# A change to a kernel

A Trainium2 kernel in Tile. Each change is traced through the code before it is run; then its result is given, and at the end why.

## The inputs

From the reference program:

~~~python
D_MODEL = 1024
BATCH = 1
SEQ = 512
DEPTH = 2
N_BRANCHES = 4
BRANCH_WIDTH = D_MODEL // N_BRANCHES
DIFF_HEADS = 4
DIFF_V_DIM = BRANCH_WIDTH // DIFF_HEADS
DIFF_QK_DIM = DIFF_V_DIM // 2
Q_BLOCK = 128
POOL_WINDOWS = (2, 4, 8, 16)
POOL_GROUP_WIDTH = BRANCH_WIDTH // 4
SCONV_WIDTH = 3
DELTA_HEADS = 4
DELTA_DK = BRANCH_WIDTH // DELTA_HEADS
DELTA_DV = BRANCH_WIDTH // DELTA_HEADS
DELTA_CONV_WIDTH = 5
DELTA_CHUNK = 64
D_FF = 2816
N_EXPERTS = 8
TOP_K = 2
D_FF_EXPERT = 2816
MOE_BLOCK = 128
N_ADA = 6
EPS = 1e-6
IN_SPLITS = (
    DIFF_HEADS * DIFF_QK_DIM, DIFF_HEADS * DIFF_QK_DIM,
    DIFF_HEADS * DIFF_QK_DIM, DIFF_HEADS * DIFF_QK_DIM,
    DIFF_HEADS * DIFF_V_DIM,
    BRANCH_WIDTH,
    BRANCH_WIDTH, BRANCH_WIDTH, BRANCH_WIDTH,
    DELTA_HEADS * DELTA_DK, DELTA_HEADS * DELTA_DK,
    DELTA_HEADS * DELTA_DV, DELTA_HEADS * DELTA_DV,
    2 * DELTA_HEADS, 2 * DELTA_HEADS,
)
IN_COLS = sum(IN_SPLITS)
F32 = jnp.float32
~~~

The reference program's inputs, by name, type and shape:

~~~text
x: float32 [1, 512, 1024]
c: float32 [1, 1024]
ada_w: float32 [2, 1024, 6144]
ada_b: float32 [2, 6144]
norm_mix_pre: float32 [2, 1024]
norm_mix_post: float32 [2, 1024]
norm_ffn_pre: float32 [2, 1024]
norm_ffn_post: float32 [2, 1024]
w_in: float32 [2, 1024, 2832]
diff_lambda: float32 [2, 4, 32]
diff_subln: float32 [2, 64]
pool_w: float32 [2, 4, 64, 64]
pool_scale: float32 [2, 256]
sconv_w: float32 [2, 3, 256]
delta_conv_w: float32 [2, 5, 768]
delta_a_log: float32 [2, 2, 4]
delta_dt_bias: float32 [2, 2, 4]
delta_norm: float32 [2, 64]
w_branch: float32 [2, 4, 256, 1024]
w_merge: float32 [2, 4, 1024, 1024]
b_merge: float32 [2, 4, 1024]
w_o: float32 [2, 1024, 1024]
ffn_w_gate: float32 [1, 1024, 2816]
ffn_w_up: float32 [1, 1024, 2816]
ffn_w_down: float32 [1, 2816, 1024]
router_w: float32 [1, 1024, 8]
router_b: float32 [1, 8]
moe_w_gate: float32 [1, 8, 1024, 2816]
moe_w_up: float32 [1, 8, 1024, 2816]
moe_w_down: float32 [1, 8, 2816, 1024]
~~~

## The kernel

This version passes the check below. Parts that the changes do not touch are left out, as marked.

~~~python
import math
from contextlib import ExitStack
import numpy as np
import concourse.bass as bass
import concourse.tile as tile
from concourse import mybir
FT = mybir.dt.float32
FR = mybir.dt.float32r
I32 = mybir.dt.int32
AF = mybir.ActivationFunctionType
OP = mybir.AluOpType
AX = mybir.AxisListType
PS = bass.MemoryType.PSUM
P = 128
T = 512
D = 1024
KT = D // P
NL = 2
F = 2816
NF = F // P
NE = 8
EPS = 1e-6
SLOPES = [2.0 ** (-2.0 * (h + 1)) for h in range(4)]
LINIT = [0.8 - 0.6 * math.exp(-0.3 * l) for l in range(NL)]
QSCALE = 32 ** -0.5
CAPS = [208, 192, 192, 192, 160, 128, 64, 64]
MOST = [2 * T // max(2, r + 1) for r in range(NE)]
# ... lines 28 to 34 stand in the diff
             ("cb", 1024), ("dz", 2560), ("q", 0), ("k", 256), ("va", 512)]
NWIN = len(WIN_ORDER)
WQ = 8
HS = [slice(0, T // 2), slice(T // 2, T)]
V_OFF = {}
_n = 0
for _name, _w in [("c", KT), ("ada_b", NL * 6 * KT), ("mix_pre", NL * KT), ("mix_post", NL * KT),
                  ("ffn_pre", NL * KT), ("ffn_post", NL * KT), ("b_merge", NL * 4 * KT), ("pool_scale", NL * 2),
                  ("sconv_w", NL * 2 * 3), ("dconv_w", NL * 6 * 5), ("subln", NL), ("dnorm", NL),
                  ("a_log", NL * 8), ("dt_bias", NL * 8), ("lam", NL * 128), ("router_b", NE)]:
    V_OFF[_name] = _n
    _n += _w
NV = _n
WB = 1280
HB = T // 2
FILL_G = 2
FILL_S = 3
FILL_A = 1
MRAW = 8
# ... lines 54 to 60 stand in the diff
FILL_T = 2
PARTS = ((0, 6), (6, 11))
KEEP = 3
FILL_B = 6
FILL_R = 2
FILL_F = 4
WAIT0 = (2, 3, 2, 3)
WAIT1 = (2, 3, 2, 3)
WAIT3 = (2, 3, 2, 3)
WAIT2 = (4, 5, 4, 5)
SUM_AT = 0
CST = [("ident", 128), ("ones", 128), ("tri", 128), ("neg", 128), ("edge", 32), ("bd2", 2), ("tok", 4), ("em8", 8),
       ("e8", 8)]
MCST = [("b1", 8), ("cap8", 8), ("wr", NW), ("wb", NW), ("e16", NW), ("lt16", NW * NW)]
NCST, NMCST = (sum(w for _, w in c) for c in (CST, MCST))
C_AT = {n: (c is MCST, sum(w for _, w in c[:i]), w) for c in (CST, MCST) for i, (n, w) in enumerate(c)}
def shape_constants():
# ... lines 78 to 83 left out
    put("ident", np.eye(P))
# ... lines 85 to 91 left out
    for half in range(2):
        for t in range(2):
            w = (2, 4, 8, 16)[2 * t + half]
            tt = np.concatenate([np.arange(8), np.arange(T - 8, T)])
            lo = np.clip(tt - w // 2, 0, T)
            hi = np.clip(tt + w // 2, 0, T)
            edge[64 * half:64 * half + 64, t] = w / (hi - lo)
# ... lines 99 to 103 left out
    put("b1", np.tile(np.array(BASE)[None] + 1, (P, 1)))
    put("cap8", np.tile(np.array(CAPS)[None], (P, 1)))
    pad = NW - len(WINDOWS)
    put("wr", np.tile(np.array([w[0] for w in WINDOWS] + [NE] * pad)[None], (P, 1)))
# ... lines 108 to 121 left out
def lay(inp):
# ... lines 123 to 175 left out
    gu = np.stack([g, u], 5)
# ... lines 177 to 180 left out
class Enc:
    def __init__(self, ctx, tc, a, out):
# ... lines 183 to 187 left out
        self.ps = self.es_ps.enter_context(tc.tile_pool(name="psum", bufs=1, space=PS))
        self.small = pool("small", 4)
        self.vec = self.cp.tile([P, NV], FT, name="vec")
        nc.sync.dma_start(self.vec, a["vec"])
        self.xp = pool("xp", 1)
        self.x = None
        self.cst = self.cp.tile([P, NCST], FT, name="cst")
        self.ident = self.C("ident")
# ... lines 196 to 201 left out
        self.pinned, self.last = False, {}
# ... lines 203 to 216 left out
    def chunk(self, src, width, keep=None):
# ... lines 218 to 238 left out
    def split(self, src, hname, lname, pool, bufs=None, shape=None):
# ... lines 240 to 243 left out
        self.nc.vector.tensor_tensor(l, src, h, op=OP.subtract)
# ... lines 245 to 248 left out
    def mm3(self, out, W, X, start, stop):
        t = self.nc.tensor
        t.matmul(out, W[0], X[0], start=start, stop=False)
        t.matmul(out, W[0], X[1], start=False, stop=False)
        self.last_mm = t.matmul(out, W[1], X[0], start=False, stop=stop).ins
# ... lines 254 to 270 left out
        self.acc = [self.bp.tile([P, T], FT, name="bt", bufs=2) for _ in range(2)]
        self.ht, self.sq = [self.bp.tile([P, T], FT, name="bo", bufs=2) for _ in range(2)]
# ... lines 273 to 281 left out
    def g_rstd(self, acc, scale, eps, wait=(2, 3)):
        nc = self.nc
        for _ in range(wait[0]):
# ... lines 285 to 293 left out
        for _ in range(wait[1]):
            yield
        R = self.pt()
# ... lines 297 to 302 left out
    def load_x(self, src, pool=None):
# ... lines 304 to 308 left out
    def g_pre(self, hv, acc, a, b, wait=(2, 3)):
        nc, s = self.nc, HS[hv]
        R = yield from self.g_rstd(acc, 1.0 / D, EPS, wait)
# ... lines 312 to 327 left out
    def g_post(self, hv, epsmul, to=None, nxt=None, wait=(2, 3, 2, 3)):
        nc, s = self.nc, HS[hv]
        R = yield from self.g_rstd(self.acc[0][:, s], 1.0 / D, EPS * epsmul, wait[:2])
# ... lines 331 to 340 left out
        if nxt:
            yield from self.g_pre(hv, acc, *nxt, wait[2:])
# ... lines 343 to 350 left out
    def g_proj(self, W, X=None):
        X = X or self.h
# ... lines 353 to 366 left out
    def proj(self, W, X=None):
        return self.drain(self.g_proj(W, X))
    def proj_half(self, W, hv):
        p = [self.mm(), self.mm()]
        for k in range(KT):
            X = [x[:, HS[hv]] for x in self.h[k]]
# ... lines 373 to 378 left out
        for _ in range(n):
# ... lines 380 to 385 left out
    def mark(self, ins):
        self.last[ins.ins.engine] = ins.ins
# ... lines 388 to 390 left out
    def set_fill(self, *gens, then=(), beside=(), every=3, after=0):
        assert self.filler is None
        side = (x for g in beside for x in g)
        self.ahead = True
        def run():
            for g in gens:
                yield from g
            self.ahead = False
            n = 0
            for g in then:
                for _ in g:
                    n += 1
                    if n % every == 0 and n >= after:
                        next(side, 0)
                    yield 1
            for _ in side:
                yield 1
        self.filler = run()
# ... lines 409 to 414 left out
    def g_bg(self, l):
# ... lines 416 to 457 left out
        pg = self.pt()
# ... lines 459 to 465 left out
        G, E, EK, EL = (sm(n) for n in ("G", "E", "EK", "EL"))
# ... lines 467 to 475 left out
    def g_conv(self, l, name, nz):
        nc = self.nc
        self.z[name] = z = []
        W = self.win(l, name)
# ... lines 480 to 567 left out
    def delta_mats(self, di):
# ... lines 569 to 599 left out
        R = dp.tile([P, 8, 2, 2, 64], FT, name="KQ").rearrange("p c a b t -> p (c a b) t")
# ... lines 601 to 637 left out
    def delta_group(self, g):
# ... lines 639 to 643 left out
        R, Mt = dl["R"], dl["Mt"]
# ... lines 645 to 654 left out
        nc.scalar.activation(Q, p, AF.Copy, scale=-1.0)
# ... lines 656 to 674 left out
        for si in range(2):
            s_ = 2 * g + si
            pair = slice(0, 4, 3) if si == 0 else slice(1, 3)
# ... lines 678 to 693 left out
            po = four()
# ... lines 695 to 724 left out
            sq = self.tmp.tile([P, 8, 64], FT, name="bt", bufs=2)
# ... lines 726 to 735 left out
        o = [self.tmp.tile([P, T], FT, name="bo", bufs=2) for _ in range(2)]
# ... lines 737 to 751 left out
    def g_dz(self, l):
        if l == 0:
            W = self.win(l, "dz")
            for m, p in enumerate((yield from self.g_proj(W))):
                self.dz_tile(m, slice(0, T), p, self.tmp.tile([P, T], FT, name="bt", bufs=2))
    def g_pool(self, l):
        nc = self.nc
        W = self.win(l, "pin")
# ... lines 760 to 796 left out
            o = self.tmp.tile([P, T], FT, name="bo", bufs=2)
# ... lines 798 to 800 left out
    def g_sconv(self, l):
        nc = self.nc
        pads = []
        W = self.win(l, "cc")
# ... lines 805 to 809 left out
        W = self.win(l, "cx")
# ... lines 811 to 821 left out
        W = self.win(l, "cb")
# ... lines 823 to 829 left out
    def start(self):
        nc, ap = self.nc, self.atp
        def sq(k):
            t = self.bp.tile([P, T], FT, name="bo", bufs=2)
# ... lines 834 to 836 left out
        a = self.bp.tile([P, T], FT, name="bt", bufs=2)
# ... lines 838 to 848 left out
        R = self.pt()
# ... lines 850 to 853 left out
        A = self.cp.tile([P, KT], FT, name="sc01")
        pq, pk = [[self.mm() for _ in range(2)] for _ in range(2)]
        pv = [self.pt() for _ in range(2)]
        for q in range(4):
# ... lines 858 to 883 left out
            for kk in range(2):
                k = 2 * q + kk
                t = self.bp.tile([P, T], FT, name="bo", bufs=2)
# ... lines 887 to 891 left out
                st, sp = k == 0, k == KT - 1
# ... lines 893 to 900 left out
    def attn_in(self, l):
# ... lines 902 to 938 left out
                t = self.bp.tile([P, T], FT, name="bo", bufs=2)
# ... lines 940 to 945 left out
        else:
            for name in ("q", "k", "dz"):
                qk(name, 0)
            W = self.win(l, "va")
# ... lines 950 to 970 left out
    def attention(self, l):
# ... lines 972 to 977 left out
        for pr in range(2):
            AT = []
            for hh in range(2):
# ... lines 981 to 983 left out
                at = ap.tile([P, 4, T], FT, name=f"AT{hh}", bufs=1)
                AT.append(at)
                hs = slice(32 * h, 32 * h + 32)
                for qb in range(4):
                    qs = slice(qb * P, qb * P + P)
                    ex, sm = [], self.small.tile([P, 2], FT, name="asum")
# ... lines 990 to 1020 left out
            sq = self.tmp.tile([P, T], FT, name="bt", bufs=2)
# ... lines 1022 to 1031 left out
            rb = self.tmp.tile([P, T], FT, name="bt", bufs=2).rearrange("p (a b c) -> p a b c", a=4, b=2)
# ... lines 1033 to 1036 left out
            oo = self.tmp.tile([P, T], FT, name="bo", bufs=2)
            nc.vector.scalar_tensor_tensor(oo, o, g, pR, op0=OP.mult, op1=OP.mult)
            self.oa.append(self.osplit(oo, 0, pr))
    def g_merge(self, l, i, o, first):
# ... lines 1041 to 1045 left out
        for j in range(4):
            W = self.chunk(self.a["w_gb"][(l * 4 + i) * 4 + j], 256)
            for mm, p in enumerate((yield from self.g_proj(W[:KT]))):
# ... lines 1049 to 1059 left out
                if first:
                    self.mg.append(self.xp.tile([P, T], FT, name=f"x{m}", bufs=1))
                    nc.vector.scalar_tensor_tensor(self.mg[m], th, 1.0, pb, op0=OP.add, op1=OP.mult)
                else:
                    t = self.tmp.tile([P, T], FT, name="bt", bufs=2)
                    nc.vector.scalar_tensor_tensor(t, th, 1.0, pb, op0=OP.add, op1=OP.mult)
                    nc.gpsimd.tensor_tensor(self.mg[m], self.mg[m], t, op=OP.add)
    def mixer(self, l, ada, late, to):
        nc, tc = self.nc, self.tc
        self.lay = l
        with ExitStack() as es:
            self.op = es.enter_context(tc.tile_pool(name=f"op{l}", bufs=1))
            self.tmp = self.bp
            with ExitStack() as es2:
# ... lines 1074 to 1085 left out
                self.set_fill(*[part[c] for c in FILL_ORD],
                              then=[self.g_merge(l, 0, self.oa, True), self.g_pool_out(l), self.g_oc(), self.g_merge(l, 1, self.ob, False),
                                    self.g_merge(l, 2, self.oc, False), self.g_merge(l, 3, None, False)],
                              beside=ad, every=ADA_E, after=ADA_AT)
                self.attention(l)
                self.end_gens()
            with ExitStack() as es2:
                self.dp = es2.enter_context(tc.tile_pool(name=f"dp{l}", bufs=1))
                with tc.tile_pool(name=f"dt{l}", bufs=1) as self.di:
                    self.delta_tm(l)
                with tc.tile_pool(name=f"dj{l}", bufs=1) as self.di:
                    self.delta_kq(l)
                self.dq = es2.enter_context(tc.tile_pool(name=f"dq{l}", bufs=1))
                with tc.tile_pool(name=f"dk{l}", bufs=1) as di:
                    self.delta_mats(di)
                with tc.tile_pool(name=f"dg{l}", bufs=1) as self.dg:
# ... lines 1102 to 1115 left out
            if l == NL - 1:
                with tc.tile_pool(name="hr", bufs=1) as hr:
# ... lines 1118 to 1131 left out
    def ffn(self, ada, to, nxt):
        nc = self.nc
        with self.tc.tile_pool(name="ff", bufs=1) as fp:
# ... lines 1135 to 1150 left out
            for hv in range(2):
                for j in range(2):
                    p = []
                    for n in "gu":
                        W = kept.get((n, j))
                        if W is None:
                            ks = keep.get((n, j))
                            W = self.chunk(self.a[f"ffn_{n}"][j], 256, self.parts(fp, ks) if ks else None)
# ... lines 1159 to 1167 left out
            for n, (j0, j1) in enumerate(PARTS):
                nf = 2 * (j1 - j0)
                act_tiles(nf, 4 if n == 0 else 0)
                for j in range(max(j0, 2), j1):
                    self.fill(FILL_F)
                    G = self.chunk(self.a["ffn_g"][j], 256)
# ... lines 1174 to 1176 left out
                if j1 < NF // 2:
                    for q in range(2):
                        ps = [self.pt() for _ in range(4)]
                        for j in range(j0, j1):
                            self.fill(2)
                            W = self.chunk(self.a["ffn_d"][j, :, q * D:q * D + D], 512)
# ... lines 1183 to 1205 left out
            spare = [([f"k{i}" for i in range(4)], 1), ([f"a{x}{f}" for f in (10, 11) for x in "HL"], 1),
                     (["sl", "sl", "sy", "sy"], 2)][:KEEP]
            for hv in range(2):
                for q in range(2):
                    ps = [self.pt() if hv == 0 else self.mm() for _ in range(2)]
                    for j in range(j0, j1):
                        W = kept.get((q, j))
                        if W is None:
# ... lines 1214 to 1217 left out
                            W = self.chunk(self.a["ffn_d"][j, :, q * D:q * D + D], 512, ks)
                            if ks:
                                kept[q, j] = W
                        for k in range(2):
                            f = 2 * (j - j0) + k
                            X = [x[:, HS[hv]] for x in act[f]]
# ... lines 1224 to 1230 left out
                        if q == 1 and j == j0 + SUM_AT:
                            self.drain(g_sum(hv, 0, first))
                    first = ps
# ... lines 1234 to 1238 left out
        for k4 in range(2):
# ... lines 1240 to 1245 left out
    def tm_rstd(self, src, eps, out=None, both=False):
# ... lines 1247 to 1250 left out
            t = self.bp.tile([P, T], FT, name="bo", bufs=2)
# ... lines 1252 to 1262 left out
    def tokens_out(self, hr, wo, gain, a, b):
        nc, t = self.nc, self.nc.tensor
        G, A, B = (self.st.tile([P, WB], FT, name="raw", bufs=3)[:, :D] for _ in range(3))
# ... lines 1266 to 1279 left out
        self.Ry, self.lo = self.cp.tile([P, 4], FT, name="Ry"), self.cp.tile([P, 4, 8], FT, name="lo")
        def turn(b):
            for k4 in range(2):
                q = self.pt()
                for kk in range(4):
                    t.transpose(q[:, kk * P:kk * P + P], self.x[4 * k4 + kk][:, b * P:b * P + P], self.ident)
                nc.scalar.activation(self.xT[2 * b + k4], q, AF.Copy)
        def parts():
            return [self.st.tile([P, WB], FR, name=f"w{x}", bufs=2)[:, :T] for x in "HL"]
# ... lines 1289 to 1318 left out
            y[b, i] = self.bp.tile([P, T], FT, name="bt", bufs=2)
# ... lines 1320 to 1340 left out
        def residual(b, p):
            R = self.tm_rstd(p, 4.0 * EPS, self.Ry[:, b:b + 1])
# ... lines 1343 to 1346 left out
        def logits(b):
            R, lo = self.Rt[:, b:b + 1], self.lo[:, b]
# ... lines 1349 to 1352 left out
        def norm(b):
            h = (hr if b % 2 else self.st).tile([P, D], FT, name="ada", bufs=1)
            R = self.Rt[:, b:b + 1]
# ... lines 1356 to 1366 left out
        for b in range(4):
            def step(i, k, p):
                if b == 0 and k % 2:
                    old_part(4 * i + k // 2)
                at = 8 * i + k
# ... lines 1372 to 1397 left out
    def route(self, mp, mk):
        nc = self.nc
        room = [mp.tile([P, T], FT, name=f"cc{i}", bufs=1) for i in range(2)]
# ... lines 1401 to 1408 left out
        tt = nc.vector.tensor_tensor
        red = nc.vector.tensor_reduce
        lo = self.lo
# ... lines 1412 to 1427 left out
        A = mk.tile([P, 4, 8], FR, name="rA")
        tt(A, oh[0], oh[1], op=OP.add)
# ... lines 1430 to 1434 left out
        nc.tensor.matmul(ppv, ltri, A, start=True, stop=False)
# ... lines 1436 to 1461 left out
        W, ps = t(4, 8), t(4)
        tt(W, lo, bc(mx[0]), op=OP.subtract)
        nc.scalar.activation(W, W, AF.Exp)
        red(ps, W, axis=AX.X, op=OP.add)
        nc.vector.reciprocal(ps, ps)
        tt(W, W, bc(ps), op=OP.mult)
        tt(W, W, A, op=OP.mult)
        red(ps, W, axis=AX.X, op=OP.add)
        nc.vector.reciprocal(ps, ps)
        tt(W, W, bc(ps), op=OP.mult)
# ... lines 1472 to 1475 left out
        return dict(key=keyR, pw=pwR, ids=ids, cr=cr, ints=ints)
    def windows(self, R, mk):
        nc = self.nc
        b0, b1 = (self.bp.tile([P, T], FT, name="bo", bufs=2) for _ in range(2))
        c = lambda x, n, m: x[:, n:n + m]
        s2 = lambda x, n, m: c(x, n, NW * m).rearrange("p (a b) -> p a b", a=NW)
        tt = nc.vector.tensor_tensor
        red = nc.vector.tensor_reduce
        act, wc, we, wn = (c(b0, i * NW, NW) for i in range(4))
        nw = c(b0, 4 * NW, 1)
        sel, q = s2(b0, 128, 8), s2(b0, 256, 8)
        tt(sel, self.C("wr").unsqueeze(2).to_broadcast([P, NW, 8]), self.C("e8")[:, None, :].to_broadcast([P, NW, 8]),
           op=OP.is_equal)
        for dst, src in ((wc, R["cr"]), (we, R["ids"])):
            tt(q, sel, src[:, None, :].to_broadcast([P, NW, 8]), op=OP.mult)
# ... lines 1491 to 1498 left out
        tt(sel, sel, row(act), op=OP.mult)
        tab = [mk.tile([P, NW], FT, name=f"ktab{i}") for i in range(3)]
        for dst, src in zip(tab, (self.C("wr"), we, self.C("wb"))):
            tt(q, sel, row(src), op=OP.mult)
# ... lines 1503 to 1507 left out
    def gu(self):
        return self.ps.tile([P, 2, T], FT, name="gu", bufs=2)
    def spare(self, k):
        return self.xp.tile([P, T], FT, name=f"x{k}", bufs=1)
    @staticmethod
    def blocks(cap):
        return [(0, cap, 1)] if cap <= P else [(0, P, 1), (P, cap - P, 2 if cap - P <= 64 else 1)]
    def slots(self, pool, keycol, cap):
        OH = pool.tile([P, 4, 256], FR, name="OH", bufs=1)
        for b in range(4):
            self.nc.vector.tensor_scalar(OH[:, b, :cap], self.iota[:, :cap], keycol(b), None, op0=OP.is_equal)
        return OH
    def slot_info(self, pool, OH, pwcol):
        nc = self.nc
        tp = pool.tile([P, 4, 2], FT, name="tp", bufs=1)
        nc.vector.tensor_copy(tp[:, :, 0], self.C("tok"))
        nc.vector.tensor_copy(tp[:, :, 1], pwcol)
        p = self.gu()[:, 0]
        for b in range(4):
            nc.tensor.matmul(p[:, 0:2], OH[:, b, :P].bitcast(FT), tp[:, b], start=b == 0, stop=b == 3)
        ip = pool.tile([P, 2], FT, name="ip", bufs=1)
        nc.vector.tensor_copy(ip, p[:, 0:2])
        return ip
# ... lines 1531 to 1537 stand in the diff
        for c, (s0, m, _) in enumerate(bl):
            for b in range(4):
                nc.tensor.matmul(p[:m, 2 * c:2 * c + 2], OH[:, b, s0:s0 + m], self.tokr[:, b], start=b == 0, stop=b == 3)
        for c, (s0, m, _) in enumerate(bl):
            nc.vector.tensor_copy(ix[:m, c:c + 1], p[:m, 2 * c:2 * c + 1])
            x = pool.tile([P, D], FT, name="xg", bufs=2)
            nc.gpsimd.indirect_dma_start(out=x[:m], out_offset=None, in_=self.hd,
                                         in_offset=bass.IndirectOffsetOnAxis(ap=ix[:m, c:c + 1], axis=0))
            rows.append(x)
        if first:
            nc.gpsimd.memset(ix, 0)
            self.hold = ix[0:1, 0:1]
        for _ in range(GATHER_WAIT):
# ... lines 1551 to 1557 stand in the diff
                    nc.tensor.transpose(p[:, kk * 256 + s0:kk * 256 + s0 + m], rows[c][:m, k * P:k * P + P],
                                        self.ident[:m, :m])
# ... lines 1560 to 1566 stand in the diff
            yield
    def wnext(self, pool):
        self.wfetch(pool)
        return self.wready.pop(0)
    def wfetch(self, pool, n=2):
        while len(self.wready) < n and self.wseq:
            src, i, plain = self.wseq.pop(0)
            self.wready.append(self.wchunk(pool, src()(i), plain))
    def wchunk(self, pool, src, plain):
        self.nw += 1
        if self.wide and not plain and self.nw % (WIDE + 1) == 0:
            n = self.nw // (WIDE + 1) % 2 * 4
            r = [self.bp.tile([P, T], FT, name=f"f{n + i}", bufs=1) for i in range(4)]
            for i in range(4):
                self.nc.sync.dma_start(r[i], src[:, i * T:i * T + T])
        else:
            t = pool.tile([P, 2048], FT, name="mraw", bufs=MRAW)
            if self.hold is not None:
                self.nc.gpsimd.tensor_copy(t[0:1, 0:1], self.hold)
                self.hold = None
            self.nc.sync.dma_start(t, src)
# ... lines 1588 to 1591 left out
        for i in range(2):
            h = pool.tile([P, D], FR, name="mH", bufs=4)
            l = pool.tile([P, D], FR, name="mL", bufs=4)
            n = len(r) // 2
            for k in range(n):
                s = slice(k * D // n, (k + 1) * D // n)
                x = r[n * i + k]
                self.mark(self.nc.scalar.activation(h[:, s], x, AF.Copy))
                self.mark(self.nc.vector.tensor_tensor(l[:, s], x, h[:, s], op=OP.subtract))
            out.append((h, l))
        return out
    def gate_up(self, pool, e, j):
        nc, t = self.nc, self.nc.tensor
        X, n = e["X"], e["cap"]
        a = pool.tile([P, 2, 512], FR, name="ma", bufs=2)
        if n > P:
            pp = [self.gu(), self.gu()]
            for kh in range(2):
                W = self.wnext(pool)
                if kh and "OH" in e and e["base"] == BASE[ORDER[7]]:
                    self.fill()
                for i in range(2):
                    for k4 in range(4):
                        k = 4 * kh + k4
                        for f in range(2):
                            s = slice(k4 % 2 * T + i * 256 + f * P, k4 % 2 * T + i * 256 + f * P + P)
                            w = [x[:, s] for x in W[k4 // 2]]
                            t.matmul(pp[i][:, f, :2 * n], w[0], X[k][:, :, :n], start=k == 0, stop=False)
                            self.mark(t.matmul(pp[i][:, f, :n], w[1], X[k][:, 0, :n], start=False, stop=k == KT - 1))
            v = []
            for i in range(2):
                lo = self.spare(4 + i).rearrange("p (f s) -> p f s", f=2)[:, :, :n]
                nc.scalar.activation(lo, pp[i][:, :, n:2 * n], AF.Copy)
                x = self.spare(6 + i).rearrange("p (f s) -> p f s", f=2)[:, :, :n]
                nc.vector.tensor_tensor(x, pp[i][:, :, :n], lo, op=OP.add)
                v.append(x)
            s = self.bp.tile([P, T], FT, name="bt", bufs=2).rearrange("p (f s) -> p f s", f=2)[:, :, :n]
            nc.scalar.activation(s, v[0], AF.Silu)
            nc.vector.tensor_tensor(v[1], s, v[1], op=OP.mult)
            nc.scalar.activation(a[:, :, :n], v[1], AF.Copy)
            for s0, m, cp in self.blocks(n):
                at = self.low_at(n, s0, m)
                nc.vector.tensor_tensor(a[:, :, at:at + m], v[1][:, :, s0:s0 + m], a[:, :, s0:s0 + m], op=OP.subtract)
            return a
        pg = self.gu()[:, 0]
        for kh in range(2):
            W = self.wnext(pool)
# ... lines 1639 to 1654 stand in the diff
        nc.vector.tensor_tensor(y, s, v[:, 256:512], op=OP.mult)
# ... lines 1656 to 1686 stand in the diff
                        t.matmul(o[:2 * m], x, w[0], start=st, stop=False)
                        t.matmul(o[:2 * m], x, w[1], start=False, stop=sp)
                    else:
                        at = self.low_at(e["cap"], s0, m)
                        self.mm3(o[:m], (a[:, f, s0:s0 + m], a[:, f, at:at + m]), w, st, sp)
    def store(self, pool, e):
# ... lines 1693 to 1699 stand in the diff
                    nc.vector.tensor_tensor(yh, o[:m], t[:m], op=OP.add)
                elif h == 0:
                    nc.scalar.activation(yh, o[:m], AF.Copy)
                else:
                    nc.vector.tensor_copy(yh, o[:m])
                nc.gpsimd.dma_start(self.yd[e["base"] + s0:e["base"] + s0 + m, h * T:h * T + T], yh)
    def g_places(self, R, mk, mp):
        nc = self.nc
        tt = nc.vector.tensor_tensor
        sc = self.bp.tile([P, T], FT, name="bo", bufs=2)
# ... lines 1710 to 1720 left out
        tt(ok, ok, sel, op=OP.mult)
        tt(v(code), v(sel), con("b1"), op=OP.mult)
        q = t()
        tt(q, ok, key, op=OP.mult)
        tt(code, code, q, op=OP.add)
        yield
        nc.vector.scalar_tensor_tensor(low, sel, 4096.0, code, op0=OP.mult, op1=OP.subtract)
        hi, lo = t(4), t(4)
        red = nc.vector.tensor_reduce
        red(hi, v(code), axis=AX.X, op=OP.max)
        red(lo, v(low), axis=AX.X, op=OP.max)
        nc.vector.tensor_scalar(lo, lo, -1.0, 4096.0, op0=OP.mult, op1=OP.add)
        tt(ok, ok, pw, op=OP.mult)
        self.row, self.wrow = [], []
        def keep(name, i, w):
            a, b = mk.tile([P, 4], I32, name="i" + name), mk.tile([P, 4], FT, name="w" + name)
            nc.vector.tensor_copy(a, i)
            nc.vector.tensor_copy(b, w)
            self.row.append(a)
            self.wrow.append(b)
        self.info = mk.tile([P, 4, 4], FT, name="info")
        ws = []
        for n, x in (("lo", lo), ("hi", hi)):
            w = t(4)
            ws.append(w)
# ... lines 1746 to 1752 left out
        for n, x in enumerate((lo, *ws)):
# ... lines 1754 to 1756 left out
        tt(d, lo, hi, op=OP.subtract)
        tt(d, d, mine, op=OP.mult)
        tt(hi, hi, d, op=OP.add)
        tt(d, ws[1], mine, op=OP.mult)
        tt(d, ws[1], d, op=OP.subtract)
# ... lines 1762 to 1766 left out
    def g_xt(self):
        for b in range(4):
            for h in range(2):
                self.nc.sync.dma_start(self.xt[b * P:b * P + P, h * T:h * T + T], self.xT[2 * b + h])
            yield
    def g_out(self, pool, e):
# ... lines 1773 to 1775 left out
        bl = self.blocks(e["cap"])
# ... lines 1777 to 1779 left out
        for c, (s0, m, _) in enumerate(bl):
            for b in range(4):
                nc.tensor.matmul(p[:m, 4 * c:4 * c + 4], e["OH"][:, b, s0:s0 + m].bitcast(FT), self.info[:, b],
                                 start=b == 0, stop=b == 3)
# ... lines 1784 to 1789 left out
            t = pool.tile([P, 2 * D], FT, name="mraw", bufs=MRAW)
# ... lines 1791 to 1800 left out
        for b in range(4):
# ... lines 1802 to 1804 left out
            R = self.tm_rstd([half(f, 0), half(f, 1)], EPS)
# ... lines 1806 to 1815 left out
        for c, (s0, m, _) in enumerate(bl):
# ... lines 1817 to 1822 left out
        for c, (s0, m, _) in enumerate(bl):
# ... lines 1824 to 1832 left out
        for c, (s0, m, _) in enumerate(bl):
# ... lines 1834 to 1837 left out
    def finish(self, e):
        nc = self.nc
        for c, (s0, m, cp) in enumerate(self.blocks(e["cap"])):
# ... lines 1841 to 1845 left out
                    t = self.bp.tile([P, T], FT, name="bt", bufs=2)[:m]
                    nc.scalar.activation(t, o[m:2 * m], AF.Copy)
                    nc.vector.scalar_tensor_tensor(y[h], t, w, y[h], op0=OP.mult, op1=OP.add)
            R = self.tm_rstd(y, EPS)
# ... lines 1850 to 1855 left out
    def sum_rows(self, pool):
        nc = self.nc
        for b in range(4):
            for i in range(2):
                g = pool.tile([P, D], FT, name="xg", bufs=2)
                self.rows_of(g, self.yd, self.row[i][:, b:b + 1])
# ... lines 1862 to 1867 left out
    def all_rows(self, pool):
        nc = self.nc
        for b in range(4):
# ... lines 1871 to 1873 left out
            R = self.tm_rstd(f, EPS)
# ... lines 1875 to 1879 left out
    def g_gain(self, mk):
        g = self.scale_col(1, 5, "ffn_post", False)
        self.G = mk.tile([P, D], FT, name="G")
        for k4 in range(2):
            p = self.gu()[:, 0]
            for kk in range(4):
                k = 4 * k4 + kk
                self.nc.tensor.matmul(p[:, kk * P:kk * P + P], g[:, k:k + 1].to_broadcast([P, P]), self.ident, start=True,
                                      stop=True)
            self.nc.scalar.activation(self.G[:, k4 * T:k4 * T + T], p, AF.Copy)
            yield
    def moe(self):
        nc, tc = self.nc, self.tc
        with ExitStack() as es:
            mk = es.enter_context(tc.tile_pool(name="mk", bufs=1))
            self.mcst = mk.tile([P, NMCST], FT, name="mcst")
            nc.sync.dma_start(self.mcst, self.a["mcst"])
            keep = R = self.routed
            ints = R["ints"]
            self.es_ps.close()
            mw = es.enter_context(tc.tile_pool(name="mw", bufs=1))
            with tc.tile_pool(name="mps", bufs=1, space=PS) as self.ps:
                ex = {}
                def g_prepare(n):
# ... lines 1904 to 1916 stand in the diff
                        ex["tab"] = self.windows(R, mk)
# ... lines 1918 to 1947 stand in the diff
                tab = ex["tab"]
                self.wide = False
                self.f = [self.bp.tile([P, T], FT, name=f"f{k}", bufs=1) for k in range(KT)]
                n = nc.values_load(ints[0:1, 9 + NW:10 + NW], min_val=0, max_val=1)
                with tc.For_i(0, n):
                    self.store(mw, prev[0])
                    self.sum_rows(mw)
                with tc.For_i(0, n):
                    it = mk.tile([P, 1], FT, name="kit")
                    nc.vector.memset(it, 0.0)
                    n = nc.values_load(ints[0:1, 8 + NW:9 + NW], min_val=0, max_val=len(WINDOWS))
                    with tc.For_i(0, n) as i:
                        e = nc.sync.value_load(ints[0:1, bass.ds(i + 8, 1)], min_val=0, max_val=NE - 1)
                        w16 = mw.tile([P, NW], FT, name="w16")
                        m16 = mw.tile([P, NW], FT, name="m16")
                        cur = mw.tile([P, 2], FT, name="wcur")
                        m8 = mw.tile([P, 8], FT, name="m8")
                        nc.vector.tensor_scalar(m16, self.C("e16"), it, None, op0=OP.is_equal)
                        for j, t in enumerate((tab[0], tab[2])):
# ... lines 1967 to 1969 left out
                        kc = mw.tile([P, 2, 4], FT, name="wkc")
                        k32 = mw.tile([P, 4, 8], FT, name="wk32")
                        for j, n_ in enumerate(("key", "pw")):
                            nc.vector.tensor_tensor(k32, keep[n_], m8[:, None, :].to_broadcast([P, 4, 8]), op=OP.mult)
                            nc.vector.tensor_reduce(kc[:, j], k32, axis=AX.X, op=OP.add)
                        nc.vector.tensor_scalar(kc[:, 0], kc[:, 0], cur[:, 1:2], None, op0=OP.subtract)
                        nc.vector.tensor_scalar(it, it, 1.0, None, op0=OP.add)
                        OH = self.slots(mw, lambda b: kc[:, 0, b:b + 1], P)
                        ip = self.slot_info(mw, OH, kc[:, 1])
                        x = dict(X=[], cap=P)
                        self.drain(self.g_gather(mw, x, OH, P, 1))
                        src = lambda c: self.a["moe_w"][bass.ds(e * 33 + c, 1)].rearrange("a p m -> (a p) m")
                        self.wseq = [(lambda: src, c, False) for c in range(3 * nj)]
                        for j in range(nj):
                            self.down(mw, x, j, self.gate_up(mw, x, j))
                        o = self.bp.tile([P, T], FR, name="bt", bufs=2)
                        nc.vector.tensor_scalar(o, self.iota, ip[:, 0:1], None, op0=OP.is_equal)
                        for h in range(2):
                            y = self.spare(h)
                            nc.scalar.activation(y, x["po"][0][h], AF.Copy, scale=ip[:, 1:2])
                            yH, yL = (mw.tile([P, D], FR, name=f"m{n_}", bufs=4)[:, :T] for n_ in "HL")
                            nc.scalar.activation(yH, y, AF.Copy)
                            nc.vector.tensor_tensor(yL, y, yH, op=OP.subtract)
                            for b in range(4):
                                p = self.gu()[:, 0]
                                for k, part in enumerate((yH, yL)):
                                    nc.tensor.matmul(p, o[:, b * P:b * P + P], part, start=k == 0, stop=k == 1)
                                nc.vector.tensor_tensor(self.f[2 * b + h], self.f[2 * b + h], p, op=OP.add)
                    self.all_rows(mw)
    def run(self):
        nc, tc, ctx = self.nc, self.tc, self.ctx
        dr = ctx.enter_context(tc.tile_pool(name="dr", bufs=1, space=bass.MemoryType.DRAM))
        hp = ctx.enter_context(tc.tile_pool(name="hp", bufs=1))
        self.h = [[hp.tile([P, T], FR, name=f"h{x}{k}") for x in "HL"] for k in range(KT)]
        self.bp = ctx.enter_context(tc.tile_pool(name="bp", bufs=1))
        self.xd = dr.tile([P, KT * T], FT, name="xd")
        self.hd, self.xt = (dr.tile([T, D], FT, name=n) for n in ("hd", "xt"))
        self.yd = dr.tile([NROWS, D], FT, name="yd")
        es_st = ExitStack()
        self.st = es_st.enter_context(tc.tile_pool(name="st", bufs=2))
# ... lines 2010 to 2041 left out
~~~

## The check

Each version is built for the chip and then run in the instruction-level simulator with its race detector on. The run must end, and the outputs must be finite and agree with the reference within bounds. A version can fail by a data race, a semaphore race, a deadlock, NaN or inf, wrong values, a read of memory that it has not written, or a refusal by the build. The simulator fills memory that was never written with NaN and refuses most reads of bytes that still belong to an earlier tile. Tile gives a tile its slot at its first write; tiles of one tag take their slots in the order in which the code first writes them, while other ready work may be reordered; a deadlock over slots is found when the kernel is built.

## Change 1, to the kernel above

~~~diff
--- before.py
+++ after.py
@@ -28,7 +28,9 @@
 WINDOWS = [(r, b) for r in range(NE) for b in range(CAPS[r], MOST[r], P)]
 NW = 16
 assert len(WINDOWS) <= NW
-ORDER = [0, 7, 1, 6, 2, 5, 3, 4]
+UNITS = [(0,), (1, 7), (2, 6), (5,), (3,), (4,)]
+ORDER = [r for u in UNITS for r in u]
+SMALL = 64
 BASE = [sum(CAPS[q] for q in ORDER[:ORDER.index(r)]) for r in range(NE)]
 NROWS = sum(CAPS)
 WIN_ORDER = [("dk", 1792 + 256), ("dq", 1792), ("dv", 1792 + 512), ("pin", 768), ("cc", 1280), ("cx", 1536),
@@ -54,7 +56,7 @@
 WIDE = 3
 GATHER_WAIT = 2
 FILL_O = 2
-PINNED = (1, 7)
+PINNED = ((1, 7), (2, 6), (4,))
 FILL_ORD = "pbkzqsv"
 ADA_AT = 0
 ADA_E = 3
@@ -1531,7 +1533,8 @@
     def g_gather(self, pool, e, OH, cap, par, first=False, free=0):
         nc = self.nc
         bl = self.blocks(cap)
-        p = self.gu()[:, 0]
+        bank = lambda i: self.beside[:, 0] if self.beside is not None else self.gu()[:, i]
+        p = bank(0)
         X, ix = e["X"], pool.tile([P, 2], I32, name="ix", bufs=2)
         e["ix"] = ix
         rows = []
@@ -1551,7 +1554,7 @@
             yield
         spare = [self.mm() for _ in range(free)]
         for k2 in range(4):
-            p = spare[k2 % free] if free else self.gu()[:, k2 % 2]
+            p = spare[k2 % free] if free else bank(k2 % 2)
             for kk in range(2):
                 k = 2 * k2 + kk
                 for c, (s0, m, _) in enumerate(bl):
@@ -1560,7 +1563,19 @@
             for kk in range(2):
                 k = 2 * k2 + kk
                 o = p[:, kk * 256:kk * 256 + 256]
-                x = self.h[k][par][:, :2 * (64 if cap <= 64 else 256)].rearrange("p (i s) -> p i s", i=2)
+                if e.get("pair"):
+                    if cap <= SMALL:
+                        x = e["room"][:, k * SMALL:k * SMALL + cap]
+                        (nc.scalar.activation(x, o[:, :cap], AF.Copy) if kk else nc.vector.tensor_copy(x, o[:, :cap]))
+                    else:
+                        x = self.h[k][par]
+                        nc.scalar.activation(x[:, :cap], o[:, :cap], AF.Copy)
+                        for s0, m, _ in bl:
+                            at = self.low_at(cap, s0, m)
+                            nc.vector.tensor_tensor(x[:, at:at + m], o[:, s0:s0 + m], x[:, s0:s0 + m], op=OP.subtract)
+                    X.append(x)
+                    continue
+                x = self.h[k][par][:, :512].rearrange("p (i s) -> p i s", i=2)
                 nc.scalar.activation(x[:, 0, :cap], o[:, :cap], AF.Copy)
                 nc.vector.tensor_tensor(x[:, 1, :cap], o[:, :cap], x[:, 0, :cap], op=OP.subtract)
                 X.append(x)
@@ -1639,16 +1654,8 @@
             for k4 in range(4):
                 k = 4 * kh + k4
                 w = [x[:, k4 % 2 * T:k4 % 2 * T + T] for x in W[k4 // 2]]
-                if n <= 64:
-                    for i in range(2):
-                        t.matmul(pg, X[k], w[i], start=k == 0 and i == 0, stop=k == KT - 1 and i == 1)
-                else:
-                    self.mm3(pg, (X[k][:, 0, :n], X[k][:, 1, :n]), w, k == 0, k == KT - 1)
+                self.mm3(pg, (X[k][:, 0, :n], X[k][:, 1, :n]), w, k == 0, k == KT - 1)
         v = pg[:n]
-        if n <= 64:
-            lo, v = self.spare(4)[:n], self.spare(5)[:n]
-            nc.scalar.activation(lo, pg[n:2 * n], AF.Copy)
-            nc.vector.tensor_tensor(v, pg[:n], lo, op=OP.add)
         s = self.bp.tile([P, T], FT, name="bt", bufs=2)[:n, :256]
         nc.scalar.activation(s, v[:, 0:256], AF.Silu)
         y = self.spare(6)[:n, :256]
@@ -1656,31 +1663,121 @@
         pav = pg[:, 0:2 * n].rearrange("p (f s) -> p f s", f=2)
         for f in range(2):
             nc.tensor.transpose(pav[:, f], y[:, f * P:f * P + P], self.ident[:n, :n])
-        if n <= 64:
-            a = a.bitcast(FT)
         nc.scalar.activation(a[:, :, :n], pav, AF.Copy)
-        if n > 64:
-            nc.vector.tensor_tensor(a[:, :, n:2 * n], pav, a[:, :, :n], op=OP.subtract)
+        nc.vector.tensor_tensor(a[:, :, n:2 * n], pav, a[:, :, :n], op=OP.subtract)
         return a
+    def pair_gate_up(self, pool, e):
+        nc, t = self.nc, self.nc.tensor
+        X, n = e["X"], e["cap"]
+        (s0, m0, _), (s1, m1, _) = self.blocks(n)
+        l0 = self.low_at(n, s0, m0)
+        A = self.gu()
+        p0, p1 = A[:, 0], A[:, 1]
+        for kh in range(2):
+            W = self.wnext(pool)
+            for k4 in range(4):
+                k = 4 * kh + k4
+                w = [x[:, k4 % 2 * T:k4 % 2 * T + T] for x in W[k4 // 2]]
+                st, sp = k == 0, k == KT - 1
+                self.mm3(p0, (X[k][:, :m0], X[k][:, l0:l0 + m0]), w, st, sp)
+                t.matmul(p1[:2 * m1], X[k][:, s1:s1 + 2 * m1], w[0], start=st, stop=False)
+                self.mark(t.matmul(p1[:2 * m1], X[k][:, s1:s1 + 2 * m1], w[1], start=False, stop=sp))
+        y = self.spare(6)
+        v = self.spare(4)[:m1]
+        nc.scalar.activation(v, p1[m1:2 * m1], AF.Copy)
+        s = self.bp.tile([P, T], FT, name="bt", bufs=2)[:m0, :256]
+        nc.scalar.activation(s, p0[:m0, 0:256], AF.Silu)
+        nc.vector.tensor_tensor(v, p1[:m1], v, op=OP.add)
+        nc.vector.tensor_tensor(y[:m0, 0:256], s, p0[:m0, 256:512], op=OP.mult)
+        s = self.bp.tile([P, T], FT, name="bt", bufs=2)[:m1, :256]
+        nc.scalar.activation(s, v[:, 0:256], AF.Silu)
+        nc.vector.tensor_tensor(y[:m1, 256:512], s, v[:, 256:512], op=OP.mult)
+        a = pool.tile([P, 2, 512], FR, name="ma", bufs=2)
+        def turn():
+            pav = p0[:, 0:2 * n].rearrange("p (f s) -> p f s", f=2)
+            for f in range(2):
+                t.transpose(pav[:, f, :m0], y[:m0, f * P:f * P + P], self.ident[:m0, :m0])
+                self.mark(t.transpose(pav[:, f, s1:n], y[:m1, 256 + f * P:256 + f * P + P], self.ident[:m1, :m1]))
+            nc.scalar.activation(a[:, :, :n], pav, AF.Copy)
+            for b0, m, _ in self.blocks(n):
+                at = self.low_at(n, b0, m)
+                nc.vector.tensor_tensor(a[:, :, at:at + m], pav[:, :, b0:b0 + m], a[:, :, b0:b0 + m], op=OP.subtract)
+        return a, turn
+    def small_gate_up(self, pool, e):
+        nc, t = self.nc, self.nc.tensor
+        X, n, p = e["X"], e["cap"], self.beside[:, 0]
+        for kh in range(2):
+            W = self.wnext(pool)
+            for k4 in range(4):
+                k = 4 * kh + k4
+                o = 64 * (k % 2)
+                self.mark(t.matmul(p[o:o + n], X[k], W[k4 // 2][:, k4 % 2 * T:k4 % 2 * T + T], start=k < 2, stop=k >= KT - 2))
+        v = self.spare(7)[:n]
+        nc.scalar.activation(v, p[64:64 + n], AF.Copy)
+        nc.vector.tensor_tensor(v, p[:n], v, op=OP.add)
+        s = self.bp.tile([P, T], FT, name="bt", bufs=2)[:n, :256]
+        nc.scalar.activation(s, v[:, 0:256], AF.Silu)
+        nc.vector.tensor_tensor(v[:, 256:512], s, v[:, 256:512], op=OP.mult)
+        def turn():
+            a = pool.tile([P, 2, SMALL], FT, name="sa", bufs=1)[:, :, :n]
+            pav = p[:, :2 * n].rearrange("p (f s) -> p f s", f=2)
+            for f in range(2):
+                self.mark(t.transpose(pav[:, f], v[:, 256 + f * P:256 + f * P + P], self.ident[:n, :n]))
+            nc.scalar.activation(a, pav, AF.Copy)
+            return a
+        return turn
+    def small_down(self, pool, e, j, a):
+        t, n = self.nc.tensor, e["cap"]
+        o = self.beside[:, 1]
+        W = self.wnext(pool)
+        for f in range(2):
+            for h in range(2):
+                self.mark(t.matmul(o[64 * h:64 * h + n], a[:, f], W[f][:, h * T:h * T + T],
+                                   start=j == 0 and f == 0, stop=j == NF // 2 - 1 and f == 1))
+    def small_store(self, e):
+        nc, n = self.nc, e["cap"]
+        y = self.bp.tile([P, T], FT, name="bo", bufs=2)
+        nc.scalar.activation(y, self.beside[:, 1], AF.Copy)
+        for h in range(2):
+            nc.gpsimd.dma_start(self.yd[e["base"]:e["base"] + n, h * T:h * T + T], y[64 * h:64 * h + n])
+    def pair(self, pool, big, small, begun):
+        nj = NF // 2
+        self.beside = self.gu()
+        turn_small = a0 = None
+        for j in range(nj + 1):
+            if j < nj:
+                a, turn = self.pair_gate_up(pool, big)
+            if j:
+                sa = turn_small()
+                self.down(pool, big, j - 1, a0, 2)
+                if j == nj:
+                    self.store(pool, big)
+            if j < nj:
+                turn()
+                turn_small = self.small_gate_up(pool, small)
+            if j:
+                self.small_down(pool, small, j - 1, sa)
+            if j == 0:
+                begun()
+            a0 = a
+        self.small_store(small)
+        self.beside = None
     @staticmethod
     def low_at(n, s0, m):
         return n if s0 else 2 * n - m
-    def down(self, pool, e, j, a):
+    def down(self, pool, e, j, a, fills=1):
         t = self.nc.tensor
         bl = self.blocks(e["cap"])
         if j == 0:
             e["po"] = [[self.mm() for _ in range(2)] for _ in bl]
         W = self.wnext(pool)
         for f in range(2):
-            if f:
+            if f or fills > 1:
                 self.fill()
             st, sp = j == 0 and f == 0, j == NF // 2 - 1 and f == 1
             for c, (s0, m, cp) in enumerate(bl):
                 for h in range(2):
                     o = e["po"][c][h]
-                    if e["cap"] <= 64:
-                        self.mark(t.matmul(o[:m], a[:, f, :m], W[f][:, h * T:h * T + T], start=st, stop=sp))
-                        continue
                     w = [x[:, h * T:h * T + T] for x in W[f]]
                     if cp == 2:
                         x = a[:, f, s0:s0 + 2 * m]
@@ -1693,7 +1790,7 @@
         nc = self.nc
         for c, (s0, m, cp) in enumerate(self.blocks(e["cap"])):
             for h in range(2):
-                o, yh = e["po"][c][h], self.spare(2 * c + h)[:m]
+                o, yh = e["po"][c][h], self.spare((0, 1, 3, 0)[2 * c + h])[:m]
                 if cp == 2:
                     t = self.bp.tile([P, T], FT, name="bo", bufs=2)
                     nc.scalar.activation(t[:m], o[m:2 * m], AF.Copy)
@@ -1904,13 +2001,16 @@
                     r = ORDER[n]
                     e = nc.sync.value_load(ints[0:1, r:r + 1], min_val=0, max_val=NE - 1)
                     src = lambda i: self.a["moe_w"][bass.ds(e * 33 + i, 1)].rearrange("a p m -> (a p) m")
-                    ex[n] = dict(X=[], cap=CAPS[r], src=src, base=BASE[r])
+                    u = [r in u for u in UNITS].index(True)
+                    ex[n] = dict(X=[], cap=CAPS[r], src=src, base=BASE[r], pair=len(UNITS[u]) == 2)
+                    if ex[n]["pair"] and CAPS[r] <= SMALL:
+                        ex[n]["room"] = self.spare((5, 2)[u % 2])
                     if n == 0:
                         self.wfetch(mw, 1)
                     OH = ex[n]["OH"] = self.slots(mw, lambda b: keep["key"][:, b, r:r + 1], CAPS[r])
                     yield
-                    yield from self.g_gather(mw, ex[n], OH, CAPS[r], n % 2, n == 0,
-                                             4 if n == 0 else 2 if CAPS[ORDER[n - 1]] <= P else 0)
+                    yield from self.g_gather(mw, ex[n], OH, CAPS[r], u % 2, n == 0,
+                                             4 if n == 0 else 2 if u and len(UNITS[u - 1]) == 1 and CAPS[UNITS[u - 1][0]] <= P else 0)
                 def g_windows():
                     with ExitStack() as es2:
                         self.behind(es2)
@@ -1918,30 +2018,62 @@
                     yield
                 nj = NF // 2
                 self.wready, self.wseq, self.nw, self.wide = [], [], 0, True
-                for t in range(NE * nj + 1):
-                    for tt, i in ((t, 0), (t, 1), (t - 1, 2)):
-                        if 0 <= tt < NE * nj:
-                            self.wseq.append((lambda n=tt // nj: ex[n]["src"], 3 * (tt % nj) + i,
-                                              i == 2 and CAPS[ORDER[tt // nj]] <= 64))
+                self.beside = None
+                first = [ORDER.index(u[0]) for u in UNITS]
+                def want(n, j, i):
+                    self.wseq.append((lambda: ex[n]["src"], 3 * j + i, CAPS[ORDER[n]] <= SMALL))
+                tail = None
+                for n, u in zip(first, UNITS):
+                    if len(u) == 2 and tail is not None:
+                        want(*tail)
+                        tail = None
+                    for j in range(nj + (len(u) == 2)):
+                        for i in range(2):
+                            if j < nj:
+                                want(n, j, i)
+                        if len(u) == 2:
+                            if j:
+                                want(n, j - 1, 2)
+                            for i in range(2):
+                                if j < nj:
+                                    want(n + 1, j, i)
+                            if j:
+                                want(n + 1, j - 1, 2)
+                        else:
+                            if tail is not None:
+                                want(*tail)
+                            tail = n, j, 2
+                if tail is not None:
+                    want(*tail)
                 self.drain(g_prepare(0))
                 prev = None
-                more = {0: lambda: [self.g_gain(mk), g_windows(), self.g_xt()], 1: lambda: [self.g_places(R, mk, mw)],
-                        7: lambda: [self.g_out(mw, ex[7])]}
-                for n in range(NE):
-                    self.pinned = n in PINNED
-                    for j in range(nj):
-                        a = self.gate_up(mw, ex[n], j)
+                more = {(0,): lambda: [self.g_gain(mk), g_windows(), self.g_xt()], UNITS[1]: lambda: [self.g_places(R, mk, mw)],
+                        UNITS[-1]: lambda: [self.g_out(mw, ex[7])]}
+                for i, (n, u) in enumerate(zip(first, UNITS)):
+                    self.pinned = u in PINNED
+                    after = [n + len(u) + k for k in range(len(UNITS[i + 1]))] if i + 1 < len(UNITS) else []
+                    def begun(u=u, after=after):
+                        gens = [g_prepare(m) for m in after]
+                        gens += more[u]() if u in more else []
+                        if gens:
+                            self.set_fill(*gens)
+                    if len(u) == 2:
                         if prev is not None:
-                            pe, pj, pa = prev
-                            self.down(mw, pe, pj, pa)
-                            if pj == nj - 1:
-                                self.store(mw, pe)
-                        if j == 0:
-                            gens = [g_prepare(n + 1)] if n + 1 < NE else []
-                            gens += more[n]() if n in more else []
-                            if gens:
-                                self.set_fill(*gens)
-                        prev = ex[n], j, a
+                            self.down(mw, *prev)
+                            self.store(mw, prev[0])
+                            prev = None
+                        self.pair(mw, ex[n], ex[n + 1], begun)
+                    else:
+                        for j in range(nj):
+                            a = self.gate_up(mw, ex[n], j)
+                            if prev is not None:
+                                pe, pj, pa = prev
+                                self.down(mw, pe, pj, pa, 1 + (len(after) > 1))
+                                if pj == nj - 1:
+                                    self.store(mw, pe)
+                            if j == 0:
+                                begun()
+                            prev = ex[n], j, a
                     self.end_fill()
                 self.down(mw, *prev)
                 self.finish(prev[0])
~~~

### Trace

1. Hunks in order.
 - Constants: `UNITS`, `ORDER = [0,1,7,2,6,5,3,4]`, `SMALL = 64`, and `BASE` follows. `PINNED` becomes unit tuples.
 - `g_gather`: PSUM comes from `bank`, either `self.beside[:, 0]` or a `gu` tile. A pair entry writes `e["room"]` (tag x5 or x2) or a packed `self.h[k][par]`.
 - `gate_up` and `down` lose their `n <= 64` branches. `down` gains `fills`.
 - New: `pair_gate_up`, `small_gate_up`, `small_down`, `small_store`, `pair`. Tags are gu, x4, x6, x7, bt, bo, ma and a new "sa".
 - `store` uses spares (0,1,3,0).
 - `moe`: `wseq` order, plain flag, `par = u % 2`, unit loop.

2. Bases. Rank 4 is still last in `ORDER`, so `BASE[4]` = 1200-160 = 1040 as before. `gate_up`'s test `BASE[ORDER[7]]`, `g_out(mw, ex[7])` and `finish` still meet rank 4. `put("b1", ...BASE + 1)` is built from the new `BASE`, so stores and lookups agree.

3. Weight order.
 - Unit (0,): gates j=0; gates j=1, down 0; ...; the tail (0,10,2) is appended before unit (1,7). The code consumes it with `self.down(mw, *prev)` before `self.pair`. These agree.
 - Pair j=0: big gates, small gates. j=1: big gates, big down 0, small gates, small down 0. j=11: big down 10, small down 10. `pair` calls `pair_gate_up`, `down`, `small_gate_up`, `small_down` in that order with the same bounds.
 - Unit (5,): `tail` is None and `prev` is None, which agree. `first` = [0,1,3,5,6,7], and n+1 names ranks 7 and 6.
 - Could prefetch read `ex[3]` too early? The last `small_down` fetches (3,0,0). `begun` ran at j=0 with `g_prepare(3)` first, and two fills per `down` from j=1 reach `ex[n] = dict(...)`. `n` is a parameter of `want`, so the lambda holds the right value.

4. Packed layout, n=192. `blocks` gives (0,128,1) and (128,64,2). `low_at(192,0,128)` = 256 and `low_at(192,128,64)` = 192. High is 0..191, low of block 1 is 192..255, low of block 0 is 256..383, all within 512. `X[k][:, s1:s1 + 2*m1]` is 128..255: high then low, 128 output partitions. The turned `a` uses the same offsets, and `down` reads `a[:, f, 128:256]` and `a[:, f, 256:384]`. Every column read has been written.

5. `par`: units 0..5 give 0,1,0,1,0,1, so the next unit's gather writes the other `h` tile. The small rank writes only `room`: 8 × 64 = 512 columns, all filled. Rooms are x2 for (1,7) and x5 for (2,6).
 Does another tile need x2 while it is live? `store` now skips 2, and the pair functions use 4, 6, 7. Is x5 disturbed? It is filled during (1,7), where no printed line takes `spare(5)`, and it is read through (2,6). Unit (3,), the next `gate_up` with n > 128, takes x5 after those reads. `spare(0)` appears twice in `store`; the second write waits for the first DMA, which precedes it in code.

6. The gu slots (bufs=2, two banks each). `beside` keeps one slot for a whole pair and `A` takes the other. A(j+1) needs A(j) released; its last reads are in `turn()` of trip j, ahead of `pair_gate_up` of j+1. That closes without a cycle.
 A filler gather during `down` falls between `pair_gate_up` and `turn()`. It takes `self.beside[:, 0]`, so no third gu tile is wanted there. `g_gain` runs in unit (0,), when `beside` is None. `g_places` runs in (1,7); its printed lines take no PSUM, and some of its lines are left out.

7. `beside[:, 0]` is shared by the small accumulation and the gather. Can a gather destroy a live sum? `small_gate_up(j)` reads its sum into `v` before returning. At trip j+1 `turn_small()` writes the transposes and copies them to `sa`; only then does `down` call `fill`. No printed call between those points fills. Within one gather step, index matmuls and their copies, or transposes and their copies, complete in code before the `yield`, so nothing is pending in the bank when the step ends. A generator left after `self.beside = None` calls `bank` afresh.

8. Accumulation flags. `small_gate_up` sends even k to partitions 0–63 and odd k to 64–127, with `start=k < 2`. The Trainium skill's PSUM page says a first matmul clears the bits of the bank only in the written 32-partition quadrants, so k=1 leaves the even sum alone. `small_down` starts h=0 and h=1 in separate halves of bank 1 at j=0, f=0. Gathers use bank 0, so their starts cannot clear this sum. `small_store` reads 128 partitions, both halves of 64 written.

9. Operands. Start partition 64 with 64 rows fits a column tile, which the skill's TensorE page allows at 0/32/64/96, and the contraction uses 128 rows. Two column tiles in one bank are allowed. `room`, plain weights and `sa` are all FT; the big path is all FR. Each vector instruction reads PSUM at most once: `tensor_tensor(v, p[:n], v)`, and `y` from `s` and `p0`. The plain return is left out, but the old `W[f][:, h*T...]` shows its form, two 1024-wide halves, which `W[k4 // 2]` also needs.
 In `turn()`, `p0` columns 0..383 are overwritten after `y` was formed from it. Transposes of 128 and 64 rows share that bank, but their row ranges overlap at row 0, so they are not two disjoint row tiles.

10. The mm banks. Big `po` takes four and is stored at j == nj, before the next unit's first `down`. The gather's `free` is 2 only for u=4, during rank 5, whose `po` takes two; `fills` is 1 there, so `po` gets its matmuls before that trip's fill. For other units after the first, `free` is 0.

11. Remaining tags. "ma" (2): `a(j)` is written in `turn()` after `down` reads `a0`. "sa" (1): read by `small_down` in the trip that writes it. x7 is read by `turn_small` before the next write. "bo": `g_places` may hold one, and `store` needs one at a time. mraw (8): at most two chunks wait in `wready`. "sa" adds 512 bytes per partition; the total cannot be formed.

12. Windows code. `x` has no "pair", so `e.get` gives None; cap 128 takes the `mm3` path; `beside` is None; `prev` is (ex[7], 10, a) for `finish`. Names resolve.

13. The riskiest new access is the gather's write to `beside[:, 0]` amid the small expert's sums; `small_gate_up` reading its sum into `v` before returning, with no fill between the transposes and their copy to `sa`, closes it. What remains is unseen: SBUF room for "sa" and the omitted lines of `g_places`. No fault follows from the printed lines, so the forecast is a pass.

Verdict before the run: it passes the check (chance of passing: 77 in 100).

### Result

The version passed the check. It also gave the right result on a Trainium2 chip.

## Why change 1 passed

A near version deadlocked:

~~~text
DeadlockException: Deadlock detected!
Tile x5_15390 (needed by I-15391, InstActivation from kernel.py::1639) is waiting for a slot of tag 'x5' (without tag= or offset=, a tile's tag is its name) of pool 'xp' (bufs=1); all of that tag's slots are held by x5_14970.
Tile gu_15568 (needed by I-15569, InstMatmult from kernel.py::1984) is waiting for a slot of tag 'gu' (without tag= or offset=, a tile's tag is its name) of pool 'mps' (bufs=2); all of that tag's slots are held by gu_15301, gu_15456.
[cut]
~~~

From that version to this one:

~~~diff
--- before.py
+++ after.py
@@ -2005,5 +2005,5 @@
                     ex[n] = dict(X=[], cap=CAPS[r], src=src, base=BASE[r], pair=len(UNITS[u]) == 2)
                     if ex[n]["pair"] and CAPS[r] <= SMALL:
-                        ex[n]["room"] = self.spare((2, 5)[u % 2])
+                        ex[n]["room"] = self.spare((5, 2)[u % 2])
                     if n == 0:
                         self.wfetch(mw, 1)
~~~

The riskiest spot is the single slot of tags x5 and x2 (`bufs=1`) lent to a small expert as `room`. A room is filled a unit early and stays held until its expert has finished its gate and up matmuls.

In `(5, 2)[u % 2]`, unit (1,7) has `u` = 1 and takes x2, filled while rank 0 runs. Rank 0 has cap 208, so `gate_up` takes `self.spare(4 + i)` and `self.spare(6 + i)`, that is x4 to x7; `store` uses (0, 1, 3, 0). Nothing there wants x2. Unit (2,6) takes x5, filled during (1,7), whose printed code takes x4, x6 and x7, and x0, x1 and x3 in `store`.

The near version swapped the two, so rank 7's room took x5 during unit (0,). The message shows the InstActivation needing x5, by line count the `lo` copy in `gate_up`, while x5_14970, likely that room, holds the slot. That room is freed only by the last `small_gate_up` inside `pair`, which comes later. Of the two gu slots, gu_15301 is likely rank 0's `pp[1]`, unread until `lo` can be written, and gu_15456, numbered after I-15391, is a later gu tile, so the `g_gain` matmul also waits for gu.

The rule comes from the message: a tile waits until its tag's slot is free. The build found this deadlock, so no program reached a chip.

The trace in hindsight. The forecast was right. Step 5 decided it: it gave x2 to unit (1,7) and x5 to (2,6), the latter filled during (1,7), and noted that the next `gate_up` with n > 128, in unit (3,), takes x5 only after the room's reads. It did not say that rank 0's own `gate_up` takes x5, which is the collision the near run shows. Steps 6 and 11 leaned on left-out lines of `g_places` and on an unformed SBUF total, and step 9 on the left-out plain return; the simulator pass and the right result on the chip settle those doubts for this version.

To carry over. When a change fills a single-slot tile one stage early for a later stage, list every tag that the stage running meanwhile takes, including scratch in its large-size branch, and check that the held tag is not among them.
